# A change to a kernel

A Trainium2 kernel in raw Bass. Each change is traced through the code before it is run; then its result is given, and at the end why.

## The inputs

From the reference program:

~~~python
D_MODEL = 1024
BATCH = 1
SEQ = 128
DEPTH = 2
DEC_BATCH = 1
DEC_SEQ = 512
PAST_LEN = 256
GRID_W = 64
EPS = 1e-6
ROPE_THETA = 10000.0
BLOCK = 128
N_BRANCH = 3
A_HEADS = 8
A_NOPE = 64
A_ROPE = 32
A_QK = A_NOPE + A_ROPE
A_V = 64
Q_LORA = 384
KV_LORA = 256
B_GROUPS = 8
B_WIDTH = 512
B_CHUNK = 128
C_HEADS = 8
C_KV_HEADS = 2
C_GROUP = C_HEADS // C_KV_HEADS
C_HEAD_DIM = 64
WINDOW = 128
P_HEADS = 8
N_KEYS = 128
N_EXPERTS = N_KEYS * N_KEYS
P_QDIM = 256
P_TOPK = 16
TOKEN_BLOCK = 128
IN_SIZES = (Q_LORA, KV_LORA, A_ROPE, 2 * B_WIDTH, C_HEADS * C_HEAD_DIM,
            C_KV_HEADS * C_HEAD_DIM, C_KV_HEADS * C_HEAD_DIM, N_BRANCH * D_MODEL)
IN_DIM = sum(IN_SIZES)
IN_OFFSETS = tuple(sum(IN_SIZES[:i + 1]) for i in range(len(IN_SIZES) - 1))
kernel_name = 'hybrid_diffusion_prefix_trunk_step'
~~~

The reference program's inputs, by name, type and shape:

~~~text
x_prompt: float32 [1, 128, 1024]
x_sample: float32 [1, 512, 1024]
c: float32 [1, 1024]
cache_mla_ckv: float32 [1, 2, 256, 256]
cache_mla_krope: float32 [1, 2, 256, 32]
cache_swa_k: float32 [1, 2, 256, 2, 64]
cache_swa_v: float32 [1, 2, 256, 2, 64]
c_ctx: float32 [1024]
w_mod: float32 [2, 1024, 6144]
b_mod: float32 [2, 6144]
g_attn_norm: float32 [2, 1024]
w_in: float32 [2, 1024, 5536]
g_q_lora: float32 [2, 384]
w_uq: float32 [2, 384, 768]
g_kv_lora: float32 [2, 256]
w_ukv: float32 [2, 256, 1024]
g_qk_a_q: float32 [2, 96]
g_qk_a_k: float32 [2, 96]
w_o_a: float32 [2, 512, 1024]
g_v_b: float32 [2, 512]
w_s_b: float32 [2, 8, 128, 128]
b_s_b: float32 [2, 8, 128]
w_o_b: float32 [2, 512, 1024]
g_qk_c_q: float32 [2, 64]
g_qk_c_k: float32 [2, 64]
sink_c: float32 [2, 8]
w_o_c: float32 [2, 512, 1024]
w_out: float32 [2, 1024, 1024]
g_ffn_norm: float32 [2, 1024]
w_pq: float32 [2, 1024, 2048]
peer_keys: float32 [2, 8, 2, 128, 128]
peer_u: float32 [2, 16384, 1024]
peer_v: float32 [2, 16384, 1024]
~~~

## The kernel

This version passes the check below. Parts that the changes do not touch are left out, as marked.

~~~python
from contextlib import ExitStack
import concourse.bass as bass
from concourse import mybir
ALU = mybir.AluOpType
ACT = mybir.ActivationFunctionType
AX = mybir.AxisListType
F32 = mybir.dt.float32
U32 = mybir.dt.uint32
P = 128
D = 1024
L = 2
NT = 5
NKT = NT + 2
DK = D // P
EPS = 1e-6
H = 8
NOPE, ROPE, AQK = 64, 32, 96
QL, KVL = 384, 256
CD, CKV = 64, 2
TOPK = 16
NEXP = 128 * 128
SLOTS = H * TOPK
NEG = -1e30
LOW = -3.0e38
GELU_A = 0.7978845608028654
GELU_B = 0.044715
# ... lines 27 to 31 left out
NG = _at
UNIT = 2048
# ... lines 34 to 46 left out
UNO = {}
# ... lines 48 to 52 left out
NU = 3
# ... lines 54 to 61 left out
def norm_and_inputs(l):
    s = [("rows1", l)] + [("sqr", l, "n1", t) for t in TILES]
    s += [("n1", l, 0)]
    for t in TILES:
        s += [("n1", l, t + 1)] if t + 1 < NT else []
        s += [("hT1", l, t)]
    s += [("ctx", l)]
    for t in TILES:
        s += [("kv", l, t), ("sqr", l, "ckvN", t)]
    for t in TILES:
        s += [("cq", l, t), ("ckvN", l, t)]
    s += [("outlat", l), ("ckvT", l, 0)]
    for t in TILES:
        s += [("sqr", l, "cqN", t)]
    for k in range(NKT):
        s += [("ukv", l, k, 0), ("sqr", l, "kaN", k), ("ukv", l, k, 1)]
        s += [("cqN", l, k)] if k < NT else []
        s += [("ckvT", l, k + 1)] if k + 1 < NT else [("cqT", l, k + 1 - NT)]
        s += [("kaN", l, k)]
        s += [("kaT", l, k - 1)] if k else []
        s += [("u", l, k)] if k < NT else [("uq", l, k - NT, 0), ("uq", l, k - NT, 1), ("sqr", l, "qaN", k - NT)] + ([("qaN", l, k - NT - 1)] if k > NT else [])
    s += [("kaT", l, NKT - 1)]
    for t in range(NKT - NT, NT):
        s += [("cqT", l, t + 1)] if t + 1 < NT else []
        s += [("uq", l, t, 0), ("uq", l, t, 1), ("sqr", l, "qaN", t), ("qaN", l, t - 1)]
    for t in TILES:
        s += [("v", l, t), ("sqr", l, "vN", t)] + ([("vN", l, t - 1)] if t else [("qaN", l, NT - 1)])
    for t in TILES:
        s += [("kc", l, t)] + ([("vN", l, NT - 1)] if t == 0 else []) + [("sqr", l, "kcN", t)]
    for t in TILES:
        s += [("vm", l, t)]
    for t in TILES:
        s += [("qc", l, t), ("kcN", l, t), ("sqr", l, "qcN", t)] + ([("qcN", l, t - 1)] if t else [])
        s += {2: [("kcT", l, 0), ("kcT", l, 1)], 3: [("kcT", l, 2)], 4: [("kcT", l, 3), ("kcT", l, 4), ("qcN", l, 4)]}.get(t, [])
    return s + [("outkv", l)]
def attention(l):
    units = [(t, m, h) for t in TILES for m in range(2) for h in range(H)]
    n = len(units)
    s = [("qT", l, 0, 0)]
    for u in range(n + 2):
        if u < n:
            s += [("s", l) + units[u]]
        if 1 <= u <= n:
            s += [("PT", l) + units[u - 1]]
        if u % H == 5 and u + 3 < n:
            s += [("qT", l) + units[u + 3][:2]]
        if u >= 2:
            t, m, h = units[u - 2]
            s += [("O", l, t, m, h)]
            if h == H - 1:
                s += [("om", l, t, m)]
# ... lines 113 to 120 stand in the diff
    for bc in range(6):
        for t in tiles:
            s += [("g", l, bc, t), ("p", l, bc, t)]
    s += [("mT", l, tiles[0])]
    for j, t in enumerate(tiles):
        s += ([("mT", l, tiles[j + 1])] if j + 1 < len(tiles) else []) + [("o", l, t, 0)]
    for j, t in enumerate(tiles):
        s += [("o", l, t, 1), ("n2", l, t)]
        s += [("hT2", l, tiles[j - 1])] if j else []
    return s + [("hT2", l, tiles[-1])]
def route(l, gid, early=None):
    s = []
# ... lines 133 to 144 stand in the diff
def mod_items(l):
    s = []
# ... lines 147 to 228 stand in the diff
NUMBER = {}
_seen = {}
for _it in ITEMS:
    _seen[_it[0]] = _seen.get(_it[0], 0) + 1
    NUMBER[_it] = _seen[_it[0]]
ONE = ("mod", "kv", "cq", "ukv", "u", "uq", "v", "vm", "qc", "kc", "g", "p", "o", "ckvT", "cqT", "kcT", "sc", "pq", "sw")
PAIR = ("hT1", "hT2", "kaT", "mT", "qT", "s", "PT", "oT")
BANK, BEFORE, ACC_BEFORE = {}, {}, {}
_held = [()] * 8
_used = [-1] * 8
_open = False
def _take(it, bank, n):
    BANK[it] = 512 * bank
# ... lines 242 to 251 stand in the diff
        _open = False
        for _b in range(4):
            _held[_b] = (("ea",) + _it[1:], ("ex",) + _it[1:])
# ... lines 255 to 257 left out
    elif _k in PAIR:
        _take(_it, min((4, 6) if _open else (2, 4, 6), key=lambda b: max(_used[b:b + 2])), 2)
    elif _k in ONE:
        _take(_it, min(range(4, 8) if _open else range(2), key=lambda b: _used[b]), 1)
HEADS = [it for it in ITEMS if it[0] == "s"]
WIDTH = {"n1": (1, D), "ckvN": (1, KVL), "cqN": (1, QL), "kaN": (H, AQK), "qaN": (H, AQK), "vN": (1, 512), "kcN": (CKV, CD), "qcN": (H, CD)}
# ... lines 264 to 266 left out
for _it in ITEMS:
# ... lines 268 to 273 left out
MERGED_BEFORE = {}
_at = {}
for _it in ITEMS:
# ... lines 277 to 280 left out
def blocks_of(item):
# ... lines 282 to 299 left out
    if k == "pq":
        return [(l, item[2], ("pq", item[3] // 2, 0))]
    return []
LOADS = []
# ... lines 304 to 309 stand in the diff
            LOADS.append(_b)
        FINAL_ITEM[_b] = _it
NEXT_LOADS, SPACE, TURN = {}, [], []
_lying = [None] * NU
_turns = [0] * NU
for _n, _b in enumerate(LOADS):
    _r = min(range(NU), key=lambda r: -1 if _lying[r] is None else PLACE[FINAL_ITEM[_lying[r]]])
    if _lying[_r] is not None:
        NEXT_LOADS.setdefault(FINAL_ITEM[_lying[_r]], []).append(_n)
    _lying[_r] = _b
    _turns[_r] += 1
# ... lines 321 to 330 stand in the diff
    SAME[_n], _k = _at.get(_b, (None, 0))
    _at[_b] = (_n, _k + 1)
    TURN_OF[_n] = _k + 1
FIRST_IN = {(l, b): min(n for n in range(NSLOT) if BUF[n] == b and ETILES[n // SLOTS][0] == l) for l in range(L) for b in range(NBUF)}
# ... lines 335 to 343 stand in the diff
        semaphore = lambda n: ctx.enter_context(nc.semaphore(n))
        x = sb("x", [P, NT, D])
# ... lines 346 to 354 stand in the diff
        ss = sb("ss", [P, NSTAT])
        rstd = sb("rstd", [P, NSTAT])
        mhalf = sb("mhalf", [P, 1])
# ... lines 358 to 363 left out
        W0, HT0, R0 = NT * 1792, NT * 1792 + NU * UNIT, NT * 1792 + NU * UNIT + NT * D
        arena = sb("arena", [P, R0 + 22928])
        ar = lambda a, n: arena[:, a:a + n]
        at = lambda a, n: ar(R0 + a, n)
        zt = lambda t: ar(1792 * t, 1792)
        wring = [ar(W0 + r * UNIT, UNIT) for r in range(NU)]
        hT = lambda t: ar(HT0 + D * t, D).rearrange("p (k n) -> p k n", k=DK)
# ... lines 371 to 393 left out
        oT = lambda t: zt(t)[:, 0:1536].rearrange("p (k n) -> p k n", k=12)
# ... lines 395 to 399 left out
        scb = lambda q: at(18176 + QL * (q % 2), QL)
        cand = at(18944, 512)
        g2 = at(19456, D)
        cross = at(20480, D)
        diag = [at(21504 + P * r, P) for r in range(4)]
        index = [at(22016 + P * r, P).bitcast(U32) for r in range(2)]
        gate = [at(22272 + P * r, P) for r in range(2)]
# ... lines 407 to 413 stand in the diff
            _e[0] += n
            return arena[:, _e[0] - n:_e[0]]
        i16f = take(64)
        cv = take(32)
        ci = take(32).bitcast(U32)
        cab = take(64).bitcast(U32)
# ... lines 420 to 426 stand in the diff
        fps = ps[:, :, :].rearrange("p a n -> p (a n)")
        def psum(item):
            a = BANK[item]
            return fps[:, a:a + (D if item[0] in PAIR else 512)]
        modd = [nc.dram_tensor(f"mod_rows{l}", [2, 6144], F32, kind="Internal").ap() for l in range(L)]
        full_sem = {k: semaphore(f"full_{k}") for k in ONE + PAIR + ("O",)}
        ready_sem = {k: semaphore(f"ready_{k}") for k in ONE + PAIR + (
            "consts", "ex", "ew", "n1", "ckvN", "cqN", "kaN", "qaN", "vN", "kcN", "qcN", "om", "n2", "tk1", "tk2", "tkx", "tkg", "ea")}
        full = lambda *item: (full_sem[item[0]], NUMBER[item])
        ready = lambda *item: (ready_sem[item[0]], NUMBER[item])
        x_in, const_in, consts_in, cond_in = semaphore("x_in"), semaphore("const_in"), semaphore("consts_in"), semaphore("cond_in")
        cond_sig, cond_ready, const_ready = semaphore("cond_sig"), semaphore("cond_ready"), semaphore("const_ready")
        w_land = [semaphore(f"w_land{b}") for b in range(NU)]
        bmod_in, mod_stored = semaphore("bmod_in"), [semaphore(f"mod_stored{b}") for b in range(2)]
        rows1_in, rows2_in, g2_in = semaphore("rows1_in"), semaphore("rows2_in"), semaphore("g2_in")
        ctx_in, keys_in = semaphore("ctx_in"), semaphore("keys_in")
        sums_ready, mean_ready, root_ready = semaphore("sums_ready"), semaphore("mean_ready"), semaphore("root_ready")
        latents_stored, kv_stored, y_stored = semaphore("latents_stored"), semaphore("kv_stored"), semaphore("y_stored")
        max_ready = semaphore("max_ready")
# ... lines 446 to 452 stand in the diff
        def h2_of_slot(n):
            return h2(ETILES[n // SLOTS][1])
        block = ctx.enter_context(nc.Block())
        @block.sync
        def _(sp):
            def load(n):
                l, _, name = LOADS[n]
                _, at, size = UNO[name]
                src = ins["weights"][l:l + 1, at:at + P * size].rearrange("a (p n) -> (a p) n", p=P)
                sp.dma_start(wring[SPACE[n]][:, 0:size], src).then_inc(w_land[SPACE[n]], 16)
            row = lambda name, l: ins[name][l:l + 1]
            to_all = lambda r: r.partition_broadcast(P).rearrange("p a n -> p (a n)")
            for item in ITEMS:
                kind = item[0]
                l = item[1] if len(item) > 1 else None
                if kind == "start":
                    sp.dma_start(cond[:], ins["cond"]).then_inc(cond_in, 16)
# ... lines 470 to 486 stand in the diff
                    n = l * 6 + c
                    if n >= 2:
                        sp.wait_ge(mod_stored[n % 2], 16 * (n // 2))
                    if l and c < 2:
                        sp.wait_ge(dot_done, 2 * SLOTS)
                    src = row("b_mod", l)[:, c * D:(c + 1) * D].partition_broadcast(2).rearrange("p a n -> p (a n)")
                    sp.dma_start(modrow(c), src).then_inc(bmod_in, 16)
                elif kind == "modst":
                    c = item[2]
                    sp.wait_ge(*ready("mod", l, 2 * c + 1))
                    sp.dma_start(modd[l][:, c * D:(c + 1) * D], modrow(c)).then_inc(mod_stored[c % 2], 16)
                elif kind == "rows1":
                    for e in range(2):
                        sp.wait_ge(mod_stored[e], 16 * (3 * l + 1))
                    if l:
                        sp.wait_ge(*ready("n2", 0, NT - 1))
                        sp.wait_ge(*full("sc", 0, LAST_GROUP, 15))
# ... lines 504 to 544 left out
            sp.wait_ge(y_stored, 16 * NT)
            sp.wait_ge(latents_stored, 32 * L)
            sp.wait_ge(kv_stored, 32 * L)
        @block.gpsimd
        def _(pool):
# ... lines 550 to 552 left out
            for item in ITEMS:
                if item[0] == "sqr":
                    number, a = STAT[item[1:]]
                    cols, width = WIDTH[item[2]]
                    pool.wait_ge(sums_ready, number)
                    nc.gpsimd.tensor_scalar(ss[:, a:a + cols], ss[:, a:a + cols], 1.0 / width, EPS, ALU.mult, ALU.add).then_inc(mean_ready, 1)
                    pool.wait_ge(mean_ready, number)
                    nc.gpsimd.tensor_tensor(rstd[:, a:a + cols], ss[:, a:a + cols], mhalf[:].to_broadcast([P, cols]), ALU.pow).then_inc(root_ready, 1)
                elif item[0] == "qT" and item[2:] == (0, 0):
                    l = item[1]
# ... lines 563 to 574 stand in the diff
                            in_offset=bass.IndirectOffsetOnAxis(ap=index[n // SLOTS % 2][:, slot:slot + 1], axis=0)
                        ).then_inc(row_land[BUF[n]], 16)
        @block.tensor
        def _(pe):
            MM = nc.tensor.matmul
            TR = nc.tensor.transpose
            landed = set()
            def weight(b):
                if b not in landed:
                    landed.add(b)
# ... lines 585 to 604 stand in the diff
                        w = weight(blocks[k // 4]).rearrange("p (k n) -> p k n", k=4)
                        last = MM(dst[0:2, :], cond[:, k, :], w[:, k % 4, :], start=k == 0, stop=k == DK - 1)
                    done(last)
# ... lines 608 to 614 stand in the diff
                    done(last)
                elif kind == "hT2":
                    t = item[2]
                    pe.wait_ge(*ready("n2", l, t))
# ... lines 619 to 621 left out
                elif kind in ("kv", "cq", "u", "v", "qc", "kc"):
                    t = item[2]
# ... lines 624 to 630 stand in the diff
                    for k in range(2):
                        last = TR(dst[:, k * P:(k + 1) * P], z0(t)[:, k * P:(k + 1) * P], ident[:])
# ... lines 633 to 677 left out
                elif kind == "qT":
# ... lines 679 to 682 left out
                    else:
                        pe.wait_ge(*ready("qcN", l, t))
# ... lines 685 to 688 left out
                elif kind == "s":
                    t, m, h = item[2:]
                    ks = unit_tiles(t, m)
                    w, g = (AQK, h) if m == 0 else (CD, h // (H // CKV))
                    run = kaT if m == 0 else kcT
# ... lines 694 to 699 stand in the diff
                            pe.wait_ge(*ready("consts", l))
                        elif (t, m) == (0, 1):
                            pe.wait_ge(*ready("kcT", l, NT - 1))
# ... lines 703 to 724 left out
                elif kind == "O":
# ... lines 726 to 729 left out
                    dst = psum(("O", l, t, m, 0))
# ... lines 731 to 734 left out
                elif kind == "oT":
                    t, j = item[2:]
                    pe.wait_ge(*ready("om", l, t, j))
                    if j == 0:
                        pe.wait_ge(ob_ready, NUMBER[("vm", l, t)])
                        pieces = [otok[:, k * P:(k + 1) * P] for k in range(4)] + [zt(t)[:, k * P:(k + 1) * P] for k in range(4)]
                    else:
                        pieces = [otok[:, 512 + k * P:512 + (k + 1) * P] for k in range(4)]
                    for k, src in enumerate(pieces):
                        last = TR(dst[:, k * P:(k + 1) * P], src, ident[:])
# ... lines 745 to 757 stand in the diff
                    t = item[2]
                    pe.wait_ge(merge_ready, NUMBER[("p", l, 5, t)])
                    for k in range(DK):
                        last = TR(dst[:, k * P:(k + 1) * P], merged(t)[:, k * P:(k + 1) * P], ident[:])
                    done(last)
# ... lines 763 to 769 stand in the diff
                elif kind == "pq":
                    gid, q = item[2:]
                    ts = GROUPS[gid]
                    n = len(ts)
                    if q == 0:
# ... lines 775 to 781 stand in the diff
                    gid, q = item[2:]
                    if q == 0 and gid == 0:
                        pe.wait_ge(keys_in, 16 * (l + 1))
                    pe.wait_ge(*ready("pq", l, gid, q))
                    for j in range(len(GROUPS[gid])):
# ... lines 787 to 810 stand in the diff
                    for h in range(2):
                        lo, to = 64 * h, 64 * (1 - h)
# ... lines 813 to 815 left out
        def _(act):
            A = nc.scalar.activation
            act.wait_ge(cond_in, 16)
            A(csig[:], cond[:].rearrange("p k s -> p (k s)"), ACT.Tanh, scale=0.5).then_inc(cond_sig, 1)
            for item in ITEMS:
# ... lines 821 to 903 left out
                elif kind == "pq":
                    gid, q = item[2:]
                    n = len(GROUPS[gid]) * P
                    out(A(pqb(q)[:, 0:n], src[:, 0:n], ACT.Copy))
                elif kind == "sc":
# ... lines 909 to 920 stand in the diff
                    e = l * NT + t
                    act.wait_ge(slot_used, SLOTS * (e + 1))
                    if e:
# ... lines 924 to 945 stand in the diff
            TT, TS, STT = V.tensor_tensor, V.tensor_scalar, V.scalar_tensor_tensor
            V.memset(iota[:], 0.0)
# ... lines 948 to 955 left out
            TS(cflat, csig[:], 0.5, None, ALU.mult).then_inc(cond_ready, 1)
# ... lines 957 to 993 left out
            def top16(vals, inds, src, tmp):
                V.max(vals[:, 0:8], src)
                dve.drain()
                V.max_index(inds[:, 0:8], vals[:, 0:8], src)
                V.match_replace(tmp, vals[:, 0:8], src, LOW)
                dve.drain()
                V.max(vals[:, 8:16], tmp)
                dve.drain()
                V.max_index(inds[:, 8:16], vals[:, 8:16], tmp)
            heads_of = lambda a, h: a.rearrange("p (h n) -> p h n", h=h)
            wide = [P, 2, 16, 16]
            c4 = cand.rearrange("p (h a b) -> p h a b", h=2, a=16)
            cv3 = cv.rearrange("p (h k) -> p h k", h=2)
            for item in ITEMS:
                kind = item[0]
# ... lines 1009 to 1017 stand in the diff
                    done(last)
                    dve.drain()
                elif kind == "mod":
# ... lines 1021 to 1025 left out
                    row = modrow(c)[:, b % 2 * 512:(b % 2 + 1) * 512]
# ... lines 1027 to 1179 left out
                elif kind == "n2":
# ... lines 1181 to 1185 left out
                    STT(h2(t), x[:, t, :], r1[:], rows2[min(t, 1)][1], ALU.mult, ALU.mult)
                    dve.drain()
# ... lines 1188 to 1254 stand in the diff
                    dve.wait_ge(slot_used, SLOTS * (e + 1))
                    if t < 2:
                        dve.wait_ge(g2_in, 16 * (2 * l + t + 1))
# ... lines 1258 to 1262 left out
                elif kind == "ew":
                    t = item[2]
                    for c in range(2):
                        half = slice(c * 512, (c + 1) * 512)
                        dve.wait_ge(*full("sw", l, t, c))
                        TT(sq[:, half], psum(("sw", l, t, c)), g2[:, half], ALU.mult).then_inc(ready_sem["sw"], 1)
# ... lines 1269 to 1275 left out
        kind, b, k = name
        blocks = lambda w: w.reshape(-1, P, w.shape[1]).transpose(1, 0, 2)
        w_in = a["w_in"][l]
        first = {"cq": (0, 384), "kv": (384, 672), "u": (672, 1184), "v": (1184, 1696), "qc": (1696, 2208), "kc": (2208, 2464)}
        if kind in first:
# ... lines 1281 to 1304 left out
        for name, (_, at, size) in UNO.items():
# ... lines 1306 to 1324 left out
    mask = np.stack([np.where(k >= q, 0.0, NEG), np.where(k <= q, 0.0, NEG)], axis=1).astype(np.float32)
    pos = np.arange(4 * P)
    row, col = (pos // 64).astype(np.float32), (pos % 64).astype(np.float32)
# ... lines 1328 to 1333 left out
    rope = np.concatenate(parts, axis=1).astype(np.float32).reshape(4, P, 96).transpose(1, 0, 2)
# ... lines 1335 to 1339 left out
def kernel(**inputs):
# ... lines 1341 to 1344 left out
    ins = {n: nc.dram_tensor(f"in_{n}", v.shape, mybir.dt.from_np(v.dtype), kind="ExternalInput").ap() for n, v in arrays.items()}
    outs = {n: nc.dram_tensor(f"out_{n}", s, F32, kind="ExternalOutput").ap() for n, s in _OUTS.items()}
# ... lines 1347 to 1349 left out
~~~

## The check

Each version is built for the chip and then run in the instruction-level simulator with its race detector on. The run must end, and the outputs must be finite and agree with the reference within bounds. A version can fail by a data race, a semaphore race, a deadlock, NaN or inf, wrong values, a read of memory that it has not written, or a refusal by the build. The simulator fills memory that was never written with NaN and refuses most reads of bytes that still belong to an earlier tile.

## Change 1, to the kernel above

~~~diff
--- before.py
+++ after.py
@@ -113,8 +113,9 @@
             if m == 0 and h == 1 and t:
                 s += [("oT", l, t - 1, 0), ("oT", l, t - 1, 1)]
     return s + [("oT", l, NT - 1, 0), ("oT", l, NT - 1, 1), ("rows2", l), ("keys", l), ("g2", l, 0)]
-def turn(l, t, u):
-    return [("tk2", l, t, u), ("tkx", l, t, u), ("tkg", l, t, u)]
+def turn(l, t, u, alone):
+    s = [("tk2", l, t, u, j) for j in range(6)]
+    return s + ([("tkx", l, t, u), ("tkg", l, t, u)] if alone else [])
 def merge(l, gid):
     tiles = GROUPS[gid]
     s = []
@@ -133,12 +134,12 @@
     for q in range(17):
         s += [("pq", l, gid, q)] if q < 16 else []
         if q:
-            s += [("sc", l, gid, q - 1), ("tk1", l, gid, q - 1)]
+            s += [("sc", l, gid, q - 1)] + [("tk1", l, gid, q - 1, j) for j in range(len(GROUPS[gid]))]
         if q and q % 4 == 0 and early is not None:
-            s += turn(l, early, q // 4 - 1)
+            s += turn(l, early, q // 4 - 1, True)
     return s
 def choose(l, t):
-    return [i for u in range(4) for i in turn(l, t, u)]
+    return [i for u in range(4) for i in turn(l, t, u, False)] + [("tkx", l, t, 0), ("tkg", l, t, 0)]
 GROUPS = {0: (0, 1), 1: (2, 3, 4)}
 LAST_GROUP = max(GROUPS)
 GROUP_OF = {t: g for g, ts in GROUPS.items() for t in ts}
@@ -147,82 +148,67 @@
     for c in range(6):
         s += [("bmod", l, c), ("mod", l, 2 * c), ("mod", l, 2 * c + 1), ("modst", l, c)]
     return s
-GRP = 2
-NGRP = SLOTS // GRP
 ETILES = [(l, t) for l in range(L) for t in range(NT)]
-def tensor_cost(item):
+def pieces(items):
+    s = []
+    for i in items:
+        n = {"g": 4, "o": 4, "p": 2, "pq": 4}.get(i[0], 1)
+        s += [("part", i, j, n) for j in range(n - 1)] + [i]
+    return s
+def cost(item):
     k = item[0]
-    n = len(GROUPS[item[2]]) if k in ("pq", "sc", "tk1") else 1
-    return {"mod": 7.0, "hT2": 1.2, "g": 7.0, "p": 3.5, "mT": 1.2, "o": 7.0, "pq": 2.0 * n, "sc": .25 * n,
-            "n2": 3.0, "tk2": 9.0, "tk1": 1.0 * n}.get(k, 0.0)
-class Spread:
+    if k == "part":
+        k, n = item[1][0], len(GROUPS[item[1][2]]) if item[1][0] == "pq" else 1
+    else:
+        n = len(GROUPS[item[2]]) if k in ("pq", "sc") else 1
+    return {"mod": 7.0, "hT2": 1.2, "g": 1.76, "p": 1.76, "mT": 1.2, "o": 1.76, "pq": .5 * n, "sc": .25 * n,
+            "n2": 3.0, "tk2": 1.5, "tk1": 1.0}.get(k, 0.1)
+class Line:
     def __init__(self):
-        self.items = []
-        self.dotted = self.weighted = self.added = 0
-        self.later = []
-    def weigh(self):
-        self.items.append(("Ewt", self.weighted))
-        self.weighted += 1
-    def add(self):
-        self.items.append(("Emm", self.added))
-        self.added += 1
-        if self.added % NGRP == 0:
-            l, t = ETILES[self.added // NGRP - 1]
-            self.items += [("ea", l, t), ("ex", l, t)]
-            after = [("ew", l, t)]
-            if t == 0:
-                after.append(("g2", l, 1))
-            if l == L - 1:
-                after.append(("y", t))
-            self.later = [[("sw", l, t, 0), ("sw", l, t, 1)] + after]
-    def group(self):
-        if self.later:
-            self.items += self.later.pop(0)
-        self.items.append(("E", self.dotted))
-        self.dotted += 1
-        if self.dotted - self.weighted > 1:
-            self.weigh()
-        if self.weighted - self.added > 1:
-            self.add()
-    def flush(self):
-        while self.weighted < self.dotted:
-            self.weigh()
-        while self.added < self.weighted:
-            self.add()
-        while self.later:
-            self.items += self.later.pop(0)
-    def stretch(self, front, groups):
-        total = sum(tensor_cost(i) for i in front)
-        at = put = 0
-        for i in front:
-            while put < groups and at * groups >= (put + 0.5) * total:
-                self.group()
-                put += 1
-            self.items.append(i)
-            at += tensor_cost(i)
-        while put < groups:
-            self.group()
-            put += 1
-SEAM = 6
+        self.points = []
+    def put(self, at, items):
+        self.points += [(at, i) for i in items]
+    def spread(self, a, b, items):
+        total = sum(cost(i) for i in items)
+        at = 0.0
+        for i in items:
+            at += cost(i)
+            self.points.append((a + (b - a) * at / total, i))
+    def slots(self, l):
+        n = l * NT * SLOTS
+        for s in range(NT * SLOTS):
+            self.put(s, [("E", n + s)])
+            self.put(s + .4, [("Ea", n + s)])
+            self.put(s + LAG, [("Emm", n + s)])
+        for t in range(NT):
+            end = (t + 1) * SLOTS - 1 + LAG
+            self.put(end + .1, [("ea", l, t), ("ex", l, t)])
+            after = [("sw", l, t, 0), ("sw", l, t, 1), ("ew", l, t)] + ([("g2", l, 1)] if t == 0 else []) + ([("y", t)] if l == L - 1 else [])
+            self.put(end + 2.1, after)
+    def items(self):
+        return [i for _, i in sorted(self.points, key=lambda p: p[0])]
+LAG = 1.6
 def schedule():
-    s = Spread()
-    s.items += [("start",), ("consts", 0)] + mod_items(0)
+    s = [("start",), ("consts", 0)] + mod_items(0)
     for l in range(L):
-        s.items += norm_and_inputs(l) + attention(l) + merge(l, 0)
+        s += norm_and_inputs(l) + attention(l) + merge(l, 0)
         r = route(l, 0, 0)
         at = r.index(("pq", l, 0, 6))
-        s.items += r[:at]
-        s.stretch(r[at:], 6)
-        s.stretch(choose(l, 1) + merge(l, 1) + route(l, 1), 2 * NGRP - SEAM - 12 - 6)
-        s.stretch(choose(l, 2), 12)
-        s.stretch([], SEAM + 2)
-        s.stretch(choose(l, 3), 16)
-        beneath = [("consts", 1)] + mod_items(1) if l == 0 else []
-        s.stretch(beneath, NGRP - 16)
-        s.stretch(choose(l, 4), 16)
-        s.stretch([], 2 * NGRP - 18)
-        s.flush()
-    return s.items
+        s += r[:at]
+        line = Line()
+        line.slots(l)
+        line.spread(-2, 16, pieces(r[at:]))
+        line.spread(20, 110, choose(l, 1))
+        line.spread(16, 232, pieces(merge(l, 1) + route(l, 1)))
+        line.spread(232, 250, choose(l, 2))
+        line.spread(262, 330, choose(l, 3))
+        if l == 0:
+            line.spread(300, 560, mod_items(1))
+        line.spread(390, 460, choose(l, 4))
+        s += line.items()
+        if l == 0:
+            s += [("consts", 1)]
+    return s
 ITEMS = schedule()
 PLACE = {it: i for i, it in enumerate(ITEMS)}
 assert len(PLACE) == len(ITEMS)
@@ -242,10 +228,14 @@
     BEFORE[it] = sorted({h for b in range(bank, bank + n) for h in _held[b]})
     for b in range(bank, bank + n):
         _held[b] = (("om",) + it[1:4] if it[0] == "O" else it,)
-        _used[b] = PLACE[it]
+        _used[b] = max(PLACE[it], PLACE.get(("part", it, 0, 2), 0), PLACE.get(("part", it, 0, 4), 0))
 for _it in ITEMS:
     _k = _it[0]
-    if _k == "Emm" and _it[1] % (NT * NGRP) == 0:
+    if _k == "part" and _it[2] == 0:
+        _it, _k = _it[1], _it[1][0]
+    elif _it in BANK or _k == "part":
+        continue
+    if _k == "Emm" and _it[1] % (NT * SLOTS) == 0:
         _open = True
         ACC_BEFORE[_it[1]] = sorted({h for b in range(4) for h in _held[b]})
     elif _k == "ew" and _it[2] == NT - 1:
@@ -304,6 +294,8 @@
 LOAD_NO = {}
 FINAL_ITEM = {}
 for _it in ITEMS:
+    if _it[0] == "part":
+        _it = _it[1]
     for _b in blocks_of(_it):
         if _b not in LOAD_NO:
             LOAD_NO[_b] = len(LOADS)
@@ -321,10 +313,13 @@
     SPACE.append(_r)
     TURN.append(_turns[_r])
 NSLOT = len(ETILES) * SLOTS
-NBUF = 8
+NBUF = 9
 BUF = []
-for _l, _t in ETILES:
-    BUF += [(s % 4 if _t == 0 and s < 16 else (s + 4) % 5 if _t == 0 else (s + 2) % 5 if _t == 1 else s % NBUF) for s in range(SLOTS)]
+for _l in range(L):
+    BUF += [s % 5 for s in range(20)]
+    BUF += [s % 6 for s in range(236)]
+    BUF += [(s + 2) % 6 for s in range(4)]
+    BUF += [(s + 6) % 9 for s in range(380)]
 SAME, TURN_OF = {}, {}
 _at = {}
 for _n, _b in enumerate(BUF):
@@ -335,9 +330,11 @@
 FINAL_IN = {(l, b): max(n for n in range(NSLOT) if BUF[n] == b and ETILES[n // SLOTS][0] == l) for l in range(L) for b in range(NBUF)}
 for _e, (_l, _t) in enumerate(ETILES):
     if _e >= 2:
-        assert PLACE[("tk2", _l, _t, 0)] > PLACE[("Emm", NGRP * (_e - 1) - 1)]
-    for _u in range(4):
-        assert PLACE[("tkg", _l, _t, _u)] < PLACE[("E", NGRP * _e + 16 * _u)]
+        assert PLACE[("tk2", _l, _t, 0, 0)] > PLACE[("Emm", SLOTS * (_e - 1) - 1)]
+    assert PLACE[("tkg", _l, _t, 0)] < PLACE[("E", SLOTS * _e)]
+    if _t == 0:
+        for _u in range(4):
+            assert PLACE[("tkg", _l, _t, _u)] < PLACE[("E", SLOTS * _e + 32 * _u)]
 def build(nc, ins, outs):
     with ExitStack() as ctx:
         sb = lambda n, s, d=F32: ctx.enter_context(nc.sbuf_tensor(n, s, d))
@@ -346,9 +343,10 @@
         sq = sb("sq", [P, D])
         ident = sb("ident", [P, P])
         ones = sb("ones", [1, P])
-        mask = sb("mask", [P, 2, P])
-        rope = sb("rope", [P, 4, 96])
-        gains = sb("gains", [P, NG])
+        front = sb("front", [P, NG + 2 * P + 4 * 96])
+        gains = front[:, 0:NG]
+        mask = front[:, NG:NG + 2 * P].rearrange("p (s n) -> p s n", s=2)
+        rope = front[:, NG + 2 * P:NG + 2 * P + 4 * 96].rearrange("p (t n) -> p t n", t=4)
         bs = sb("bs", [P, H])
         cond = sb("cond", [P, DK, 2])
         csig = sb("csig", [P, DK * 2])
@@ -407,7 +405,7 @@
         h2 = lambda t: zt(t)[:, 0:D]
         top_v = lambda t: zt(t)[:, 1024:1280]
         top_i = lambda t: zt(t)[:, 1280:1536].bitcast(U32)
-        ring = [at(2048 * r, 2048) for r in range(4)] + [ar(HT0, 2048), ar(HT0 + 2048, 2048), at(8192, 2048), at(10240, 2048)]
+        ring = [at(2048 * r, 2048) for r in range(4)] + [front[:, 0:2048], ar(HT0, 2048), ar(HT0 + 2048, 2048), at(8192, 2048), at(10240, 2048)]
         tmpk = [sq[:, 256 * r:256 * (r + 1)] for r in range(2)]
         _e = [R0 + 22528]
         def take(n):
@@ -420,7 +418,7 @@
         cabf = take(64)
         sel = take(64)
         esum = take(8)
-        dots, dsq, dlin, dth, dgate, wts = (take(8) for _ in range(6))
+        dots, gel, wts = (take(8) for _ in range(3))
         assert _e[0] <= R0 + 22928
         ps = ctx.enter_context(nc.psum_tensor("ps", [P, 8, 512], F32))
         acc = [ps[:, 2 * h:2 * h + 2, :].rearrange("p a n -> p (a n)") for h in range(2)]
@@ -446,7 +444,7 @@
         ob_ready = semaphore("ob_ready")
         merge_ready = semaphore("merge_ready")
         row_land = [semaphore(f"row_land{b}") for b in range(NBUF)]
-        dot_done, tanh_done, wts_done = semaphore("dot_done"), semaphore("tanh_done"), semaphore("wts_done")
+        dot_done, masks_in = semaphore("dot_done"), semaphore("masks_in")
         diag_done, slot_used, acc_free = semaphore("diag_done"), semaphore("slot_used"), semaphore("acc_free")
         def block_in(b):
             return wring[SPACE[LOAD_NO[b]]][:, 0:UNO[b[2]][2]]
@@ -470,17 +468,17 @@
                     for n in range(NU):
                         load(n)
                     sp.dma_start(ident[:], ins["ident"]).then_inc(const_in, 16)
-                    sp.dma_start(mask[:], ins["mask"]).then_inc(const_in, 16)
-                    sp.dma_start(rope[:], ins["rope"]).then_inc(const_in, 16)
+                    sp.dma_start(mask, ins["mask"]).then_inc(masks_in, 16)
+                    sp.dma_start(rope, ins["rope"]).then_inc(masks_in, 16)
                     for t in range(NT):
                         src = ins["x_prompt"][0] if t == 0 else ins["x_sample"][0, (t - 1) * P:t * P, :]
                         sp.dma_start(x[:, t, :], src).then_inc(x_in, 16)
                 elif kind == "consts":
                     if l:
-                        sp.wait_ge(*ready("oT", 0, NT - 1, 1))
-                        sp.wait_ge(*ready("qcN", 0, NT - 1))
-                        sp.wait_ge(ob_ready, NT)
-                    sp.dma_start(gains[:], to_all(row("gains", l))).then_inc(consts_in, 16)
+                        sp.wait_ge(slot_used, FINAL_IN[0, 4] + 1)
+                        sp.dma_start(mask, ins["mask"]).then_inc(masks_in, 16)
+                        sp.dma_start(rope, ins["rope"]).then_inc(masks_in, 16)
+                    sp.dma_start(gains, to_all(row("gains", l))).then_inc(consts_in, 16)
                     sp.dma_start(bs[:], row("b_s", l).rearrange("a p n -> (a p) n")).then_inc(consts_in, 16)
                 elif kind == "bmod":
                     c = item[2]
@@ -563,12 +561,14 @@
                     for n in range(l * NT * SLOTS, (l + 1) * NT * SLOTS):
                         t, slot = n // SLOTS % NT, n % SLOTS
                         if slot % 32 == 0:
-                            pool.wait_ge(*ready("tk2", l, t, slot // 32))
+                            pool.wait_ge(*ready("tk2", l, t, slot // 32, 5))
+                        if n == FIRST_IN[l, BUF[n]] and BUF[n] == 4:
+                            pool.wait_ge(*ready("oT", l, NT - 1, 1))
                         if SAME[n] is not None:
                             pool.wait_ge(slot_used, SAME[n] + 1)
-                        if n == FIRST_IN[l, BUF[n]] and BUF[n] == 4:
+                        if n == FIRST_IN[l, BUF[n]] and BUF[n] == 5:
                             pool.wait_ge(*full("pq", l, GROUP_OF[1], 15))
-                        if n == FIRST_IN[l, BUF[n]] and BUF[n] in (5, 6, 7):
+                        if n == FIRST_IN[l, BUF[n]] and BUF[n] in (6, 7, 8):
                             pool.wait_ge(*full("pq", l, LAST_GROUP, 15))
                         pool.indirect_dma_start(
                             out=ring[BUF[n]], out_offset=None, in_=ins["experts"],
@@ -585,20 +585,27 @@
                     n = LOAD_NO[b]
                     pe.wait_ge(w_land[SPACE[n]], 16 * TURN[n])
                 return block_in(b)
-            def project(dst, lhs, blocks, cols):
-                for k in range(DK):
+            def project(dst, lhs, blocks, cols, steps):
+                for k in steps:
                     w = weight(blocks[k // 4]).rearrange("p (k n) -> p k n", k=4)
                     last = MM(dst[:, 0:cols], lhs[:, k, :], w[:, k % 4, :], start=k == 0, stop=k == DK - 1)
                 return last
             pe.wait_ge(cond_ready, 1)
             for item in ITEMS:
+                if item[0] == "part":
+                    _, item, piece, count = item
+                else:
+                    count = {"g": 4, "o": 4, "p": 2, "pq": 4}.get(item[0], 1) if (("part", item, 0, 2) in PLACE or ("part", item, 0, 4) in PLACE) else 1
+                    piece = count - 1
                 kind = item[0]
                 l = item[1] if len(item) > 1 else None
                 if item in BANK:
-                    for before in BEFORE[item]:
-                        pe.wait_ge(*ready(*before))
+                    if piece == 0:
+                        for before in BEFORE[item]:
+                            pe.wait_ge(*ready(*before))
                     dst = psum(item)
-                done = lambda op: op.then_inc(full_sem[kind], 1)
+                done = lambda op: op.then_inc(full_sem[kind], 1) if piece == count - 1 else op
+                steps = lambda n: range(piece * n // count, (piece + 1) * n // count)
                 blocks = blocks_of(item)
                 if kind == "mod":
                     for k in range(DK):
@@ -608,7 +615,7 @@
                 elif kind == "hT1":
                     t = item[2]
                     if t == 0 and l == 0:
-                        pe.wait_ge(const_in, 16 * 3)
+                        pe.wait_ge(const_in, 16)
                     pe.wait_ge(*ready("n1", l, t))
                     for k in range(DK):
                         last = TR(dst[:, k * P:(k + 1) * P], hbuf(t)[:, k * P:(k + 1) * P], ident[:])
@@ -624,7 +631,7 @@
                     if kind == "kv":
                         pe.wait_ge(*ready("hT1", l, t))
                     cols = {"kv": 288, "cq": QL, "kc": 256}.get(kind, 512)
-                    done(project(dst, hT(t), blocks, cols))
+                    done(project(dst, hT(t), blocks, cols, steps(DK)))
                 elif kind == "ckvT":
                     t = item[2]
                     pe.wait_ge(*ready("ckvN", l, t))
@@ -694,6 +701,7 @@
                     if h == 0:
                         pe.wait_ge(*ready("qT", l, t, m))
                         if (t, m) == (0, 0):
+                            pe.wait_ge(masks_in, 32 * (l + 1))
                             pe.wait_ge(*ready("kaT", l, CTX[-1]))
                             pe.wait_ge(ctx_in, 64 * (l + 1))
                             pe.wait_ge(const_ready, 1)
@@ -745,13 +753,13 @@
                     done(last)
                 elif kind == "g":
                     bc, t = item[2:]
-                    done(project(dst, hT(t), blocks, 512))
+                    done(project(dst, hT(t), blocks, 512, steps(DK)))
                 elif kind == "p":
                     bc, t = item[2:]
                     if bc == 0:
                         pe.wait_ge(*ready("oT", l, t, 1))
                     w = weight(blocks[0]).rearrange("p (k n) -> p k n", k=4)
-                    for k in range(4):
+                    for k in steps(4):
                         last = MM(dst, oT(t)[:, 4 * (bc // 2) + k, :], w[:, k, :], start=k == 0, stop=k == 3)
                     done(last)
                 elif kind == "mT":
@@ -763,7 +771,7 @@
                 elif kind == "o":
                     t, c = item[2:]
                     pe.wait_ge(*ready("mT", l, t))
-                    for k in range(DK):
+                    for k in steps(DK):
                         w = weight(blocks[k // 4]).rearrange("p (k n) -> p k n", k=4)
                         last = MM(dst, merged(t)[:, k * P:(k + 1) * P], w[:, k % 4, :], start=k == 0, stop=k == DK - 1)
                     done(last)
@@ -775,7 +783,7 @@
                         pe.wait_ge(*ready("hT2", l, ts[-1]))
                     w = weight(blocks[0]).rearrange("p (k n) -> p k n", k=16)
                     out = dst[:, 0:n * P].rearrange("p (t n) -> p t n", t=n)
-                    for k in range(DK):
+                    for k in steps(DK):
                         last = MM(out, w[:, q % 2 * 8 + k, :], hT_of(ts)[:, :, k, :], start=k == 0, stop=k == DK - 1)
                     done(last)
                 elif kind == "sc":
@@ -787,24 +795,22 @@
                         last = MM(dst[:, j * P:(j + 1) * P], pqb(q)[:, j * P:(j + 1) * P], keys[:, q, :], start=True, stop=True)
                     done(last)
                 elif kind == "Emm":
-                    n = GRP * item[1]
+                    n = item[1]
                     e, s = divmod(n, SLOTS)
                     if s == 0 and e % NT:
                         pe.wait_ge(acc_free, e)
                         pe.wait_ge(*ready("ex", *ETILES[e - 1]))
                     elif s == 0:
-                        for before in ACC_BEFORE[item[1]]:
+                        for before in ACC_BEFORE[n]:
                             pe.wait_ge(*ready(*before))
-                    for odd in range(2):
-                        pe.wait_ge(row_land[BUF[n + odd]], 16 * TURN_OF[n + odd])
-                    pe.wait_ge(diag_done, n + 2)
+                    pe.wait_ge(row_land[BUF[n]], 16 * TURN_OF[n])
+                    pe.wait_ge(diag_done, n + 1)
                     for c in range(2):
-                        for odd in range(2):
-                            for h in range(2):
-                                lo, to = 64 * h, 64 * (h ^ odd)
-                                last = MM(acc[h][to:to + 64, c * 512:(c + 1) * 512], diag[(n + odd) % 4][lo:lo + 64, lo:lo + 64],
-                                          ring[BUF[n + odd]][lo:lo + 64, D + c * 512:D + (c + 1) * 512], start=s == 0, stop=s == SLOTS - 2)
-                    last.then_inc(slot_used, 2)
+                        for h in range(2):
+                            lo, to = 64 * h, 64 * (h ^ (n % 2))
+                            last = MM(acc[h][to:to + 64, c * 512:(c + 1) * 512], diag[n % 4][lo:lo + 64, lo:lo + 64],
+                                      ring[BUF[n]][lo:lo + 64, D + c * 512:D + (c + 1) * 512], start=s < 2, stop=s >= SLOTS - 2)
+                    last.then_inc(slot_used, 1)
                 elif kind == "sw":
                     t, c = item[2:]
                     pe.wait_ge(*ready("ex", l, t))
@@ -909,12 +915,14 @@
                     gid, q = item[2:]
                     n = len(GROUPS[gid]) * P
                     if q >= 2:
-                        act.wait_ge(*ready("tk1", l, gid, q - 2))
+                        act.wait_ge(*ready("tk1", l, gid, q - 2, len(GROUPS[gid]) - 1))
                     out(A(scb(q)[:, 0:n], src[:, 0:n], ACT.Copy))
                 elif kind == "tkx":
                     t, u = item[2:]
-                    act.wait_ge(*ready("tk2", *item[1:]))
-                    g = gate[(l * NT + t) % 2][:, u * 32:(u + 1) * 32]
+                    act.wait_ge(*ready("tk2", l, t, u if t == 0 else 3, 5))
+                    g = gate[(l * NT + t) % 2]
+                    if t == 0:
+                        g = g[:, u * 32:(u + 1) * 32]
                     out(A(g, g, ACT.Exp))
                 elif kind == "ex":
                     t = item[2]
@@ -924,22 +932,17 @@
                         act.wait_ge(*full("sw", *ETILES[e - 1], 1))
                     A(cross[0:64, :], acc[1][0:64, :], ACT.Copy)
                     out(A(cross[64:128, :], acc[0][64:128, :], ACT.Copy))
-                elif kind == "E":
-                    n = GRP * item[1]
-                    c = n % 8
-                    act.wait_ge(dot_done, n + GRP)
-                    A(dsq[:, c:c + GRP], dots[:, c:c + GRP], ACT.Square, scale=(GELU_A * GELU_B) ** 0.5)
-                    A(dlin[:, c:c + GRP], dots[:, c:c + GRP], ACT.Copy, scale=GELU_A)
+                elif kind == "Ea":
+                    n = item[1]
+                    c, s = n % 8, n % SLOTS
+                    act.wait_ge(dot_done, n + 1)
+                    A(gel[:, c:c + 1], dots[:, c:c + 1], ACT.Gelu_apprx_tanh)
                     act.drain()
-                    for s in range(c, c + GRP):
-                        last = A(dth[:, s:s + 1], dsq[:, s:s + 1], ACT.Tanh, scale=dots[:, s:s + 1], bias=dlin[:, s:s + 1])
-                    last.then_inc(tanh_done, 1)
-                elif kind == "Ewt":
-                    act.wait_ge(wts_done, item[1] + 1)
-                    for n in (GRP * item[1], GRP * item[1] + 1):
-                        if n >= 4:
-                            act.wait_ge(slot_used, n - 3)
-                        A(diag[n % 4], ident[:], ACT.Copy, scale=wts[:, n % 8:n % 8 + 1]).then_inc(diag_done, 1)
+                    A(wts[:, c:c + 1], gel[:, c:c + 1], ACT.Copy, scale=gate[n // SLOTS % 2][:, s:s + 1])
+                    act.drain()
+                    if n >= 4:
+                        act.wait_ge(slot_used, n - 3)
+                    A(diag[n % 4], ident[:], ACT.Copy, scale=wts[:, c:c + 1]).then_inc(diag_done, 1)
         @block.vector
         def _(dve):
             V = nc.vector
@@ -1009,9 +1012,11 @@
                 l = item[1] if len(item) > 1 else None
                 done = lambda op: op.then_inc(ready_sem[kind], 1)
                 if kind == "start":
-                    dve.wait_ge(const_in, 16 * 3)
+                    dve.wait_ge(const_in, 16)
+                    dve.wait_ge(masks_in, 32)
                 elif kind == "consts":
                     dve.wait_ge(consts_in, 32 * (l + 1))
+                    dve.wait_ge(masks_in, 32 * (l + 1))
                     for name, d in (("qa", AQK), ("qc", CD)):
                         a, n = GAINS[name]
                         last = TS(gains[:, a:a + n], gains[:, a:a + n], float(d) ** -0.5, None, ALU.mult)
@@ -1188,67 +1193,63 @@
                     done(TT(h2(t), h2(t), rows2[min(t, 1)][2], ALU.add))
                     dve.drain()
                 elif kind == "tk1":
-                    gid, q = item[2:]
+                    gid, q, j = item[2:]
+                    t = GROUPS[gid][j]
                     dve.wait_ge(*ready("sc", l, gid, q))
-                    for j, t in enumerate(GROUPS[gid]):
-                        top16(top_v(t)[:, q * 16:(q + 1) * 16], top_i(t)[:, q * 16:(q + 1) * 16], scb(q)[:, j * P:(j + 1) * P], tmpk[j % 2][:, 0:P])
+                    top16(top_v(t)[:, q * 16:(q + 1) * 16], top_i(t)[:, q * 16:(q + 1) * 16], scb(q)[:, j * P:(j + 1) * P], tmpk[j % 2][:, 0:P])
                     done(dve.drain())
                 elif kind == "tk2":
-                    t, u = item[2:]
+                    t, u, j = item[2:]
                     e0 = l * NT + t
-                    if u == 0 and e0 >= 2:
-                        dve.wait_ge(slot_used, SLOTS * (e0 - 1))
-                    v4 = top_v(t)[:, u * 64:(u + 1) * 64].rearrange("p (h e k) -> p h e k", h=2, e=2)
-                    TT(c4, v4[:, :, 0, :].unsqueeze(3).to_broadcast(wide), v4[:, :, 1, :].unsqueeze(2).to_broadcast(wide), ALU.add)
-                    V.tensor_copy(i16f, top_i(t)[:, u * 64:(u + 1) * 64])
-                    dve.drain()
-                    for h in range(2):
+                    fi = i16f.rearrange("p (h e k) -> p h e k", h=2, e=2)
+                    if j == 0:
+                        if u == 0 and e0 >= 2:
+                            dve.wait_ge(slot_used, SLOTS * (e0 - 1))
+                        v4 = top_v(t)[:, u * 64:(u + 1) * 64].rearrange("p (h e k) -> p h e k", h=2, e=2)
+                        TT(c4, v4[:, :, 0, :].unsqueeze(3).to_broadcast(wide), v4[:, :, 1, :].unsqueeze(2).to_broadcast(wide), ALU.add)
+                        V.tensor_copy(i16f, top_i(t)[:, u * 64:(u + 1) * 64])
+                    elif j < 3:
+                        h = j - 1
                         top16(cv[:, h * 16:(h + 1) * 16], ci[:, h * 16:(h + 1) * 16], cand[:, h * 256:(h + 1) * 256], tmpk[h])
-                    dve.drain()
-                    TT(heads_of(gate[e0 % 2][:, u * 32:(u + 1) * 32], 2), cv3, cv3[:, :, 0:1].to_broadcast([P, 2, 16]), ALU.subtract)
-                    TS(cab[:, 0:32], ci, 4, None, ALU.logical_shift_right)
-                    TS(cab[:, 32:64], ci, 15, None, ALU.bitwise_and)
-                    dve.drain()
-                    V.tensor_copy(cabf, cab)
-                    dve.drain()
-                    fi = i16f.rearrange("p (h e k) -> p h e k", h=2, e=2)
-                    for e in range(2):
+                    elif j == 3:
+                        TT(heads_of(gate[e0 % 2][:, u * 32:(u + 1) * 32], 2), cv3, cv3[:, :, 0:1].to_broadcast([P, 2, 16]), ALU.subtract)
+                        TS(cab[:, 0:32], ci, 4, None, ALU.logical_shift_right)
+                        TS(cab[:, 32:64], ci, 15, None, ALU.bitwise_and)
+                        dve.drain()
+                        V.tensor_copy(cabf, cab)
+                    else:
+                        e = j - 4
                         pos = heads_of(cabf[:, e * 32:(e + 1) * 32], 2)
                         TT(c4, pos.unsqueeze(3).to_broadcast(wide), iota[:].unsqueeze(1).unsqueeze(1).to_broadcast(wide), ALU.is_equal)
                         dve.drain()
                         TT(c4, c4, fi[:, :, e, :].unsqueeze(2).to_broadcast(wide), ALU.mult)
                         dve.drain()
                         V.tensor_reduce(sel[:, e * 32:(e + 1) * 32], cand.rearrange("p (n a) -> p n a", a=16), AX.X, ALU.add)
-                        dve.drain()
-                    STT(sel[:, 0:32], sel[:, 0:32], 128.0, sel[:, 32:64], ALU.mult, ALU.add)
-                    dve.drain()
-                    done(TS(index[e0 % 2][:, u * 32:(u + 1) * 32], sel[:, 0:32], float(l * NEXP), None, ALU.add))
-                    dve.drain()
+                    if j == 5:
+                        dve.drain()
+                        STT(sel[:, 0:32], sel[:, 0:32], 128.0, sel[:, 32:64], ALU.mult, ALU.add)
+                        dve.drain()
+                        TS(index[e0 % 2][:, u * 32:(u + 1) * 32], sel[:, 0:32], float(l * NEXP), None, ALU.add)
+                    done(dve.drain())
                 elif kind == "tkg":
                     t, u = item[2:]
-                    g3 = heads_of(gate[(l * NT + t) % 2][:, u * 32:(u + 1) * 32], 2)
+                    g3 = heads_of(gate[(l * NT + t) % 2], H)
+                    if t == 0:
+                        g3 = g3[:, 2 * u:2 * u + 2, :]
+                    n = 2 if t == 0 else H
                     dve.wait_ge(*ready("tkx", *item[1:]))
-                    V.tensor_reduce(esum[:, 0:2], g3, AX.X, ALU.add)
-                    dve.drain()
-                    V.reciprocal(esum[:, 0:2], esum[:, 0:2])
-                    dve.drain()
-                    done(STT(g3, g3, 0.5, esum[:, 0:2].unsqueeze(2).to_broadcast([P, 2, TOPK]), ALU.mult, ALU.mult))
+                    V.tensor_reduce(esum[:, 0:n], g3, AX.X, ALU.add)
+                    dve.drain()
+                    V.reciprocal(esum[:, 0:n], esum[:, 0:n])
+                    dve.drain()
+                    done(TT(g3, g3, esum[:, 0:n].unsqueeze(2).to_broadcast([P, n, TOPK]), ALU.mult))
                     dve.drain()
                 elif kind == "E":
-                    n0 = GRP * item[1]
-                    c = n0 % 8
-                    for n in range(n0, n0 + GRP):
-                        dve.wait_ge(row_land[BUF[n]], 16 * TURN_OF[n])
-                        V.tensor_tensor_reduce(out=sq[:], in0=ring[BUF[n]][:, 0:D], in1=h2_of_slot(n), scale=1.0, scalar=0.0,
-                                               op0=ALU.mult, op1=ALU.add, accum_out=dots[:, n % 8:n % 8 + 1]).then_inc(dot_done, 1)
-                        dve.drain()
-                    s = n0 % SLOTS
-                    TT(dgate[:, c:c + GRP], dots[:, c:c + GRP], gate[n0 // SLOTS % 2][:, s:s + GRP], ALU.mult)
-                    dve.drain()
-                elif kind == "Ewt":
-                    c = GRP * item[1] % 8
-                    dve.wait_ge(tanh_done, item[1] + 1)
-                    STT(wts[:, c:c + GRP], dth[:, c:c + GRP], 1.0, dgate[:, c:c + GRP], ALU.add, ALU.mult).then_inc(wts_done, 1)
+                    n = item[1]
+                    dve.wait_ge(row_land[BUF[n]], 16 * TURN_OF[n])
+                    V.tensor_tensor_reduce(out=sq[:], in0=ring[BUF[n]][:, 0:D], in1=h2_of_slot(n), scale=1.0, scalar=0.0,
+                                           op0=ALU.mult, op1=ALU.add, accum_out=dots[:, n % 8:n % 8 + 1]).then_inc(dot_done, 1)
+                    dve.drain()
                 elif kind == "ea":
                     t = item[2]
                     e = l * NT + t
~~~

### Trace

1. The diff, in order.
- `turn`/`choose`: `tk2` becomes six items. `tkx`/`tkg` run once per tile, except for tile 0. `tk1` is per tile.
- Schedule: `Line` places `E` at s, `Ea` at s+.4 and `Emm` at s+1.6. `g`, `o`, `p` and `pq` are cut into `part` items.
- Bank allocation and weight loads map a part to its main item.
- `NBUF` goes 8 to 9, with new `BUF`. `gains`, `mask` and `rope` become views of `front`, which is also `ring[4]`.
- `masks_in` replaces two increments of `const_in`. Layer 1 reloads the constants after `slot_used`.
- PE: partial items, and one slot per `Emm`.
- ACT: `Gelu_apprx_tanh`, weight and diagonal per slot. DVE keeps only the dot.

2. Parts on PE. `steps` gives 2 of 8 k-values per piece for count 4, and 2 of 4 for `p`. `start=k == 0` falls in piece 0 and the stop in the last. `done` increments only when `piece == count - 1`, so the numbers in `full_sem` keep their meaning. An item without parts gets count 1 and the full range.

3. Can `Emm(0)` wait on an unfinished part? It takes banks 0-3 and waits on every holder, while a `pq` begun before it sits in bank 0 or 1. The tail `r[at:]` costs 10·6.5 + 2.5 + 3·9.2 = 95.1 over 18 positions from -2. Position 1.6 is cost 19.02. `pq` 6, 7 and 8 end at 4, 10.5 and 17; `sc` 7 is at 17.5; the `tk1` items of q=7 are at 18.5 and 19.5. `Emm(0)` falls between those two, and every started `pq` is complete. No cycle here.

4. Can a `sw` between parts of a `g` take its bank? `_used` of the open item is the place of its last piece, the largest value, and `min` over banks 4-7 picks another. `Emm` accumulates in banks 0-3. Closed.

5. Weight ring. `FINAL_ITEM` names the main item, so a replacement load follows the last piece. Within `merge`, two `g` blocks and one `p` block fill the three slots, and the next `bc` displaces blocks whose final items lie earlier. Closed.

6. Row buffers. 20 + 236 + 4 + 380 = 640. Slots 0-19 use 0-4, and slot 25 is the first on buffer 5, waiting for `pq` 15 of group 0, placed before 16. Slot 260 is the first on buffer 6 and waits for `pq` 15 of group 1, placed before 232. From 260, `(s + 6) % 9` gives 6, 7, 8, 0, 1. Each load before `E(n)` needs at most `Emm(n-5)` at n-3.4, so the order is free of cycles.

7. `front`. The first row into buffer 4 waits for `ready("oT", l, NT - 1, 1)`. That follows the PE mask reads of `s`, `qcN` through `qT`, and the `vm` chain through `ob_ready`. The layer 1 reload waits `FINAL_IN[0, 4] + 1` = 637, so slot 636 is consumed. DVE and PE then wait `masks_in` 64, both transfers in full. `NG` is left out, so whether `front` has 2048 columns cannot be formed; at least 1408 are needed from `NG`. The sum of the three old tensors is unchanged.

8. `const_in` at 16 now covers `ident` alone, with one DMA incrementing it in the printed lines. Both printed waits were changed.

9. Top-k. Every `tk2` piece ends `done(dve.drain())`, so `ready("tk2", l, t, u, 5)` counts all six. Pieces of different tiles never interleave: ranges up to 16, 20..110, 232..250, 262..330, 390..460. The `tkg` of tiles 1-4 end by 110, 250, 330 and 460, before `E` 128, 256, 384 and 512. `gate[e % 2]` is overwritten after `slot_used` reaches `SLOTS * (e0 - 1)`, past the last reader of e-2. `esum` has 8 columns for 8 heads.

10. `Emm` flags. Slot 0 writes `acc[h]` at partitions 64h, slot 1 the other half; `start=s < 2` therefore starts each half once, in separate quadrants. The Trainium skill's page "PSUM — Partial Sum Buffer" says `first_mm` clears only the quadrants written. Stop at 126 and 127 matches. `diag[n % 4]` waits `slot_used` n-3, i.e. `Emm(n-4)` done. Closed.

11. The small buffers `dots`, `gel`, `wts` have 8 columns, indexed `n % 8`. `gel` and `wts` are written and read on ACT with drains between. `dots` crosses engines: DVE writes `accum_out=dots[:, n % 8:n % 8 + 1]`, and ACT reads `dots[:, c:c + 1]` in `Ea` after `dot_done` n+1. The forward direction is held. What holds DVE's write of slot n behind ACT's read of slot n-8?

12. In `E`, the only wait is `row_land[BUF[n]]` at `16 * TURN_OF[n]`. That load was issued after `pool.wait_ge(slot_used, SAME[n] + 1)`. First trips: n=8 has five buffers, `SAME` is 3, so slot 3 is consumed; `Ea(3)` is ahead of it but column 0 was read by `Ea(0)`, earlier. Middle, n=100: six buffers, `SAME` 94, which covers `Ea(92)`. Both safe.

13. Late, n=600: `(s + 6) % 9` puts the same buffer at 591. Load 600 waits `slot_used` 592, so `Emm(591)` is done, which through `diag_done` 592 orders `Ea(591)`. Column 600 % 8 = 0 was last used by slot 592. `Ea(592)` reads `dots[:, 0:1]`, and nothing orders it before `E(600)`. Load 599 asks even less, only `Emm(590)`.

14. Could another wait on DVE supply it? `ea` waits at tile ends, 512 and 640; `mod` items end by 560, `choose(l, 4)` by 460. From roughly 570 to 639 DVE has only `E`. Engines are ordered only by semaphores. In the earlier code `NBUF = 8` gave `SAME` n-8, exactly what eight columns need; nine buffers break that by one slot.

15. Timing would usually put `Ea(592)` well before `E(600)`, so values may come out right, but the pair is unordered and the race detector is on.

16. Weighing. Parts, banks, `front`, gates and the accumulator close on their printed waits. The width of `front` and hidden uses of `const_in` stay unseen. The fault found is the write-after-read on `dots` in the stretch with nine row buffers, met first around slot 269 and beyond, where other DVE waits do not cover it. The forecast is a data race on `dots` between DVE's dot and ACT's gelu.

Verdict before the run: it fails with a data race (chance of passing: 14 in 100).

### Result

The version failed with a data race.

~~~text
RaceCondition: Single-core race (core 0)
WRITE(arena) without proper synchronization with prior op READ(arena) which is Activation instruction #1156, but this WRITE is only synchronized with Activation instructions through #1155.
Prior Instruction I-23451 : ACT Activation wait:S[dot_done]>=259 out=[dt.float32@arena_set+43090:[[43152, 128], [1, 1]]] in=[dt.float32@arena_set+43082:[[43152, 128], [1, 1]], 0, 1, 0] func=ActivationFunctionType.Gelu_apprx_tanh 
Current Instruction I-35016 : DVE TENSOR_TENSOR_REDUCE wait:S[row_land3]>=720 out=[dt.float32@sq_set:[[1024, 128], [1, 1024]], dt.float32@arena_set+43082:[[43152, 128], [1, 1]]] in=[dt.float32@arena_set+26368:[[43152, 128], [1, 1024]], dt.float32@arena_set+3584:[[43152, 128], [1, 1024]], 0, 1] isa_opcode=174 verify=True op_name=TENSOR_TENSOR_REDUCE rd1_en=True subdim=0 shape=CustomDveShape.TTSS imm2=0.0 row=1 perf_max=0 stateful=False 
~~~

## Trying a fix

Step 13 found this pair's pattern. Here the read is `Ea(258)` (`dot_done` 259), the write `E(266)`, column 2. `row_land3` at 720 is turn 45; `SAME[266]` is 257, so load 266 waits only `slot_used` 258. A DVE wait on `diag_done` n-7 supplies the missing order.

~~~diff
--- before.py
+++ after.py
@@ -1248,4 +1248,6 @@
                     n = item[1]
                     dve.wait_ge(row_land[BUF[n]], 16 * TURN_OF[n])
+                    if n >= 8:
+                        dve.wait_ge(diag_done, n - 7)
                     V.tensor_tensor_reduce(out=sq[:], in0=ring[BUF[n]][:, 0:D], in1=h2_of_slot(n), scale=1.0, scalar=0.0,
                                            op0=ALU.mult, op1=ALU.add, accum_out=dots[:, n % 8:n % 8 + 1]).then_inc(dot_done, 1)
~~~

`diag_done` reaches n-7 only when `Ea(n-8)` has finished, and its gelu read precedes that increment behind a drain, so column n % 8 is free. `Ea(n-8)` needs `dot_done` n-7 and at most `Emm(n-12)`, both earlier in the schedule, so no cycle should arise. No space is added. What remains is a fault that the stop near slot 266 hid, above all in the layer 1 reload of `front`; a pass is more likely than not. Chance of passing: 77 in 100.

The patched version passed the check.

The run confirms that the ordering on `dots` was what the version lacked, and that no second fault lay behind it in the simulator; the patched version was not run on a chip. The wait cures the fault for every reuse of a column. It reaches a little past the gelu read, to the end of the diagonal write of slot n-8, so where the row loads reach back nine slots DVE can no longer run its dot under that tail; where they reach back five or six, the row wait already orders more. The rest of the change stays.

## Why change 1 failed

A column may be written again only when its reader eight slots back is known to be done; nine-slot row reuse does not give that. The rule comes from the code and the message. In the passing kernel DVE also waited `tanh_done` in `Ewt`, issued behind the dots, besides having eight row buffers. Both went. On a chip, a lagging ACT could apply gelu to the later slot's dot.

The trace in hindsight. The trace reached the real cause; steps 11 to 13 decided it. Step 16, "met first around slot 269", is false: the first is slot 266. Slots 264 and 265 are still covered by `ew` on DVE, which through `sw` comes behind `Emm(257)`.
The patched version's pass settles the doubts of steps 7 and 8 about the width of `front` and hidden `const_in` uses, in the simulator; both had rested on left-out lines.

To carry over. When a change removes an engine's wait on its consumer or lengthens a row buffer's reuse, find what still orders each small ring written beside it: eight columns need an order that reaches at least the reader of slot n-8, by whatever wait, and the reuse of nine row buffers alone reaches only n-9.
